# A change to a kernel

A Trainium2 kernel in raw Bass. Each change is traced through the code before it is run; then its result is given, and at the end why.

## The inputs

From the reference program:

~~~python
D_MODEL = 1024
BATCH = 1
SEQ = 256
DEPTH = 1
NORM_EPS = 1e-6
L2_EPS = 1e-6
ROPE_THETA = 500000.0
NEG_INF = -1e30
GDN_HEADS = 8
GDN_DK = 128
GDN_DV = 128
GDN_CONV = 4
GDN_CHUNK = 64
NSA_HEADS = 8
NSA_GROUPS = 2
NSA_REP = NSA_HEADS // NSA_GROUPS
NSA_DK = 128
NSA_DV = 128
ROT_DIM = NSA_DK // 4
CMP_LEN = 32
CMP_STRIDE = 16
SEL_LEN = 64
SEL_TOPK = 16
WINDOW = 512
Q_BLOCK = 128
SEL_FORCE = 1e4
MEM_LEN = 256
XATTN_HEADS = 4
XATTN_DH = 128
N_EXPERTS = 32
TOP_K = 4
D_EXPERT = D_MODEL
SWIGLU_LIMIT = 7.0
SWIGLU_ALPHA = 1.702
MOE_BLOCK = 256
IN_WIDTHS = (
    GDN_HEADS * GDN_DK,
    GDN_HEADS * GDN_DK,
    GDN_HEADS * GDN_DV,
    GDN_HEADS * GDN_DV,
    GDN_HEADS,
    GDN_HEADS,
    NSA_HEADS * NSA_DK,
    NSA_GROUPS * NSA_DK,
    NSA_GROUPS * NSA_DV,
    NSA_GROUPS * NSA_DK,
    NSA_GROUPS * NSA_DV,
    NSA_GROUPS * NSA_DK,
    NSA_GROUPS * NSA_DV,
    NSA_HEADS * 3,
    D_MODEL,
    D_MODEL,
)
D_IN = sum(IN_WIDTHS)
~~~

The reference program's inputs, by name, type and shape:

~~~text
x: float32 [1, 256, 1024]
mem: float32 [1, 256, 1024]
attn_norm_g: float32 [1, 1024]
w_in: float32 [1, 1024, 8744]
gdn_conv_w: float32 [1, 4, 3072]
gdn_a_log: float32 [1, 8]
gdn_dt_bias: float32 [1, 8]
gdn_norm_g: float32 [1, 128]
cmp_pe_k: float32 [1, 32, 128]
cmp_w1_k: float32 [1, 4096, 128]
cmp_w2_k: float32 [1, 128, 128]
cmp_pe_v: float32 [1, 32, 128]
cmp_w1_v: float32 [1, 4096, 128]
cmp_w2_v: float32 [1, 128, 128]
w_branch_a: float32 [1, 1024, 1024]
w_branch_b: float32 [1, 1024, 1024]
w_mix_out: float32 [1, 1024, 1024]
xattn_norm_g: float32 [1, 1024]
mem_norm_g: float32 [1, 1024]
xattn_w_q: float32 [1, 1024, 512]
xattn_w_kv: float32 [1, 1024, 1024]
xattn_w_o: float32 [1, 512, 1024]
ffn_norm_g: float32 [1, 1024]
router_w: float32 [1, 1024, 32]
router_b: float32 [1, 32]
w_gate_up: float32 [1, 32, 1024, 2048]
b_gate_up: float32 [1, 32, 2048]
w_down: float32 [1, 32, 1024, 1024]
b_down: float32 [1, 32, 1024]
final_norm_g: float32 [1024]
~~~

## The kernel

This version passes the check below. Parts that the changes do not touch are left out, as marked.

~~~python
import math
import numpy as np
import concourse.bass as bass
from concourse import mybir
from contextlib import ExitStack
P = 128
D = 1024
KT = D // P
SEQ = 256
TT = SEQ // P
HEADS = 8
GROUPS = 2
REP = HEADS // GROUPS
DH = 128
CONV = 4
ROT = 32
CMP_LEN, CMP_STRIDE = 32, 16
NCMP = (SEQ - CMP_LEN) // CMP_STRIDE + 1
XH = 4
NE = 32
TOPK = 4
CAP = 64
# ... lines 23 to 29 stand in the diff
C_NQ = C_B + 2 * HEADS
C_KC = C_NQ + D
KV = GROUPS * DH
C_VC, C_KS, C_VS, C_KW, C_VW = (C_KC + KV * i for i in range(1, 6))
C_NG = C_KC + 6 * KV
C_MA = C_NG + 3 * HEADS
C_MB = C_MA + D
# ... lines 37 to 44 left out
SLOT = 256
RING = 4
def constants():
# ... lines 48 to 55 left out
    lv = np.zeros((P, LEVELS * P), np.float32)
# ... lines 57 to 76 left out
    return c, lv, r
def build(nc, a, dbg=None):
    f32, bf16, i32 = mybir.dt.float32, mybir.dt.bfloat16, mybir.dt.int32
    ALU, ACT, AX = mybir.AluOpType, mybir.ActivationFunctionType, mybir.AxisListType
    def cols(w, c0, k=KT, n=SLOT):
        return w[:, c0:c0 + n].rearrange("(k p) n -> p k n", p=P)
    w_in = a["w_in"]
    chunks = [cols(w_in, c) for c in range(0, 4 * D, SLOT)]
# ... lines 85 to 101 stand in the diff
    chunks += [cols(a["w_branch_b"], c) for c in range(0, D, SLOT)]
    N_MIX = len(chunks)
    chunks += [cols(a["w_mix_out"], c) for c in range(0, D, SLOT)]
    N_XQ = len(chunks)
    chunks += [cols(a["xattn_w_q"], c) for c in range(0, XH * DH, SLOT)]
# ... lines 107 to 112 stand in the diff
            return ctx.enter_context(nc.sbuf_tensor(name, shape, dt))
        def sem(name):
            return ctx.enter_context(nc.semaphore(name))
        EXPERT = KT * 2 * D + KT * D
        early = sb("early", [P, EXPERT])
        at = {"early": 0, "mid": 0}
        def part(region, name, *dims, rows=P):
# ... lines 120 to 131 left out
        hT = sb("hT", [P, KT, SEQ])
# ... lines 133 to 135 left out
        big = sb("big", [P, 32, SEQ])
        mb = sb("mb", [P, KT, SEQ])
        xkT = sb("xkT", [P, XH, SEQ])
        xv = sb("xv", [P, TT, XH * DH])
        colsA = sb("colsA", [P, P])
        colsB = sb("colsB", [P, 2 * CMP_LEN + 1])
        bspl = sb("bspl", [3 * NE, 3 * D], bf16)[:, :]
# ... lines 143 to 152 left out
        STAGE = 2 * P + 2 * TT * D
        MT_END = STAGE + KT * SEQ
# ... lines 155 to 157 left out
        mT = E(KT, SEQ)
# ... lines 159 to 180 left out
        oaT = E(HEADS, SEQ)
        at["early"] = 0
        obT = E(HEADS, SEQ)
# ... lines 184 to 187 left out
        blk = E(2, CMP_LEN, GROUPS * NCMP)
        S = [E(REP, SEQ) for _ in range(2)]
        PT = [E(TT, REP, SEQ) for _ in range(2)]
        PcT = E(HEADS, SEQ, rows=NCMP)
        w2 = E(2, DH)
        ccT = E(GROUPS * NCMP)
        vc = E(GROUPS, DH, rows=NCMP)
        s1, s1g = E(2, GROUPS * NCMP), E(2, GROUPS * NCMP)
# ... lines 196 to 199 left out
        yaT, mixT = big[:, 8:16, :], big[:, 16:24, :]
# ... lines 201 to 204 left out
        S2 = [big[:, 8 + 4 * i:12 + 4 * i, :] for i in range(2)]
        PTx = tiles(16, TT, XH, SEQ)
        xqT, xoT = big[:, 24:28, :], big[:, 28:32, :]
        names = """c_in rope_in rows_in x_in mem_in wba_in ab_in w2_in rt_in gbrow_in bias_in fg_in out_out
        cols_tr cols_ok sq_n rinv_n xn_n tr_n hT_n
        ba_mm ba_sig sp_lin sp_exp gc_ok gc_exp tp_ok tp_tr tk_ok pads
        proj_done proj_taken conv_ok sig_ok mul_ok
        lv_in sq_ok ss_mm rinv_g qk_ok bc_mm dd_ok ed_ok tab_ok pre_mm qkm_ok kd_ok vt_mm vb_ok u0_ok qd_ok t0_mm t0_ok lt_ok m1_mm m1_ok c_mm tu_ok
# ... lines 213 to 219 stand in the diff
        s = {n: sem(n) for n in names}
        ring_in = [sem(f"ring_in{i}") for i in range(RING)]
        gu_in = [sem(f"gu_in{k}") for k in range(KT)]
        dn_in = [sem(f"dn_in{k}") for k in range(KT)]
        psum = ctx.enter_context(nc.psum_tensor("psum", [P, 8 * 512], f32))
        PB = [psum[:, 512 * i:512 * (i + 1)] for i in range(8)]
        def flat2(v):
            return v.rearrange("p a b -> p (a b)")
# ... lines 228 to 233 left out
        def rw(slot):
            return ring[:, slot, :].rearrange("p (k n) -> p k n", k=KT)
# ... lines 236 to 244 left out
        hTt = M(4, P)
        ys = M(512)
        bselb = M(CAP)
# ... lines 248 to 256 stand in the diff
        mbf = mb[:, :, :].rearrange("p a b -> p (a b)")
        at["rt"] = 0
        def RT(*dims):
            return part(mbf, "rt", *dims)
        PASSES = SEQ // CAP
        NT = PASSES * NE + 2
        lg, lw, msk, oh, eqm, cand, gate = (RT(TT, NE) for _ in range(7))
# ... lines 264 to 269 left out
        wd = early[:, KT * 2 * D:EXPERT].rearrange("p (k n) -> p k n", k=KT)
# ... lines 271 to 281 left out
        def _(sp):
            sp.dma_start(X[:, :, :], a["x"].rearrange("o (t p) d -> p (o t) d", p=P)).then_inc(s["x_in"], 16)
            sp.dma_start(C[:, :], a["tab"]).then_inc(s["c_in"], 16)
            sp.dma_start(memx, a["mem"].rearrange("o (t p) d -> p (o t) d", p=P)).then_inc(s["mem_in"], 16)
            for n, src in enumerate(chunks):
                if n >= RING:
                    sp.wait_ge(s["proj_done"], n - RING + 1)
                k = src.shape[1]
                dst = ring[:, n % RING, 0:k * src.shape[2]].rearrange("p (k n) -> p k n", k=k)
                sp.dma_start(dst, src).then_inc(ring_in[n % RING], 16)
                if n == RING:
                    sp.dma_start(levels, a["levels"]).then_inc(s["lv_in"], 16)
                    sp.dma_start(R[:, :], a["rope"]).then_inc(s["rope_in"], 16)
                if n == N_VS:
                    sp.wait_ge(s["oa_ok"], 4)
                    sp.dma_start(w2[:, 0, :], a["cmp_w2_k"]).then_inc(s["w2_in"], 16)
                    sp.dma_start(w2[:, 1, :], a["cmp_w2_v"]).then_inc(s["w2_in"], 16)
# ... lines 299 to 315 stand in the diff
                    sp.dma_start(wg[:, k, :], a["w_gate_up"][bass.ds(e, 1), k * P:(k + 1) * P, :].rearrange("o p n -> (o p) n")).then_inc(gu_in[k], 16)
                for k in range(KT):
                    sp.wait_ge(s["dn_used"], n * KT + (k + 1 - KT))
                    sp.dma_start(wd[:, k, :], a["w_down"][bass.ds(e, 1), k * P:(k + 1) * P, :].rearrange("o p n -> (o p) n")).then_inc(dn_in[k], 16)
            with sp.Fori(1, NE) as e:
                expert(e, e)
            sp.wait_ge(s["pass_ok"], 1)
            many = sp.value_load(npass[0:1, 0:1], min_val=0, max_val=SEQ)
# ... lines 324 to 327 left out
            sp.wait_ge(s["fin_ok"], 1)
            sp.dma_start(a["out"].rearrange("o (t p) d -> p (o t) d", p=P), X[:, :, :]).then_inc(s["out_out"], 16)
            if dbg:
                for name, ap in dbg(scope):
                    sp.dma_start(a["dbg_" + name], ap).then_inc(s["out_out"], 16)
                sp.wait_ge(s["out_out"], 16 * (1 + len(dbg(scope))))
            else:
                sp.wait_ge(s["out_out"], 16)
        @block.tensor
        def _(pe):
            def mm(out, lhsT, rhs, start=True, stop=True):
                return pe.matmul(out, lhsT, rhs, start=start, stop=stop)
# ... lines 340 to 342 left out
            def norm_T(n):
                src = x3n if n == 3 else Xn if n < 2 else x2n
# ... lines 345 to 364 left out
            def chunk(slot, nth, turn, src, tok=False, tiles=2, half=None, kt=KT):
                bank = PB[slot % 2]
                if half in (None, 0):
                    pe.wait_ge(ring_in[slot], nth)
                    pe.wait_ge(s["proj_taken"], turn)
# ... lines 370 to 378 left out
                if half in (None, 1):
                    last.then_inc(s["proj_done"], 1)
            def chunk_n(n, src, **kw):
                chunk(n % RING, 16 * (n // RING + 1), n + 1, src, **kw)
            with pe.Fori(0, 3) as it:
                for j in range(RING):
                    chunk(j, 16 * it + 16, 4 * it + (j + 1), hT)
            norm_T(1)
            pe.wait_ge(s["tp_ok"], 1)
            pe.wait_ge(s["hT_n"], 8)
            for q in range(4):
                for t in range(TT):
# ... lines 391 to 406 stand in the diff
                if i >= 2:
                    pe.wait_ge(s["rinv_g"], i - 1)
                mm(PB[4 + i % 2], ones, flat2(sq[i % 2])).then_inc(s["ss_mm"], 1)
# ... lines 410 to 416 stand in the diff
                        pe.wait_ge(s["qk_ok"], HEADS)
                        pe.wait_ge(s["rinv_g"], HEADS)
                    elif b >= 2:
                        pe.wait_ge(s["oa_ok"], b - 1)
                    for h in range(2):
                        for t in range(TT):
                            m, k, q = slice((2 * h + t) * P, (2 * h + t + 1) * P), HEADS + 2 * b + h, 2 * b + h
                            f = slice(t * P, (t + 1) * P)
# ... lines 425 to 434 left out
            def after(b, part):
                B = b % 2
                if part == 0:
                    pe.wait_ge(s["tu_ok"], 6 * b + 6)
# ... lines 439 to 466 left out
                else:
                    pe.wait_ge(s["sqo_ok"], b + 1)
                    mm(PB[7], ones, flat2(sqo)).then_inc(s["so_mm"], 1)
            def side(b, gap):
                if b and gap < 5:
                    after(b - 1, gap)
# ... lines 473 to 488 stand in the diff
                    if lv > 1:
                        pe.wait_ge(s["tu_ok"], 6 * b + lv - 1)
                    for m in range(4):
# ... lines 492 to 498 stand in the diff
                            mm(PB[3][:, m * P:(m + 1) * P], Um[B][:, m, :], M1s[:, m, :])
                    for m in range(4):
# ... lines 501 to 547 stand in the diff
                    pe.wait_ge(s["ct_ok"], r - 1)
                for i in range(2):
# ... lines 550 to 555 stand in the diff
                st = steps[i]
                w = st["n"] * P
                if i >= 2:
                    pe.wait_ge(s["sc_read"], i - 1)
                for h in range(REP):
                    o = 2 * (i % 2) * 512 + h * w
                    last = mm(psum[:, 1024 + o:1024 + o + w], st["q"](h), st["k"](h)[:, 0:w])
                last.then_inc(s["sc_mm"], 1)
            def turned(i):
                st = steps[i]
# ... lines 566 to 571 stand in the diff
                last.then_inc(s["tp_mm"], 1)
            scores(0)
            for g in range(GROUPS):
                for j in range(4):
# ... lines 576 to 600 stand in the diff
            pe.wait_ge(s["hT_n"], 12)
            for n in range(N_XQ, N_XO):
                chunk_n(n, hT)
            pe.wait_ge(s["proj_taken"], N_XO + 2)
# ... lines 605 to 615 left out
            pe.wait_ge(s["pv_ok"], 6)
# ... lines 617 to 650 left out
            def down(t, e):
# ... lines 652 to 658 left out
                for k in range(KT):
                    pe.wait_ge(dn_in[k], 32 * t + 16 * (e + 1))
# ... lines 661 to 688 left out
            pe.wait_ge(s["prep_ok"], 1)
# ... lines 690 to 697 left out
        def _(act):
            def fn(out, in_, f=ACT.Copy, **kw):
                return act.activation(out, in_, f, **kw)
            def norm(n, src, junk):
                for t in range(TT):
                    fn(junk[:, t, :], src[:, t, :], ACT.Square, accum_out=stat[:, n, 0, t:t + 1])
                act.drain()
# ... lines 705 to 707 left out
                act.drain()
                fn(stat[:, n, 2, :], stat[:, n, 1, :], ACT.Exp, scale=-0.5).then_inc(s["rinv_n"], 1)
            act.sem_inc(s["proj_taken"], 2)
# ... lines 711 to 715 left out
            fn(gates[:, :, :], PB[7][:, 0:TT * 3 * HEADS].rearrange("p (t n) -> p t n", t=TT), ACT.Sigmoid).then_inc(s["ba_sig"], 1)
# ... lines 717 to 720 left out
            act.drain()
# ... lines 722 to 729 left out
            with act.Fori(0, 3) as it:
                for j in range(RING):
                    act.wait_ge(s["proj_done"], 4 * it + (j + 1))
                    act.wait_ge(s["conv_ok"], 4 * it + (j + 1))
                    fn(raw[:, j % 2, :, CONV - 1:], PB[j % 2].rearrange("p (a b) -> p a b", b=SEQ)).then_inc(s["proj_taken"], 1)
                    act.wait_ge(s["conv_ok"], 4 * it + (j + 3))
                    fn(csg[:, j % 2, :], cy[:, j % 2, :], ACT.Sigmoid).then_inc(s["sig_ok"], 1)
            act.preload_act_table_set("natural_log_exp_and_others")
# ... lines 738 to 750 stand in the diff
                    act.wait_ge(s["qk_ok"], i - 1)
                fn(flat2(lnr[i % 2]), PB[4 + i % 2], ACT.Ln, bias=eps)
                act.drain()
                fn(lnr[i % 2], lnr[i % 2], ACT.Exp, scale=-0.5).then_inc(s["rinv_g"], 1)
# ... lines 755 to 762 stand in the diff
                    fn(flat2(u), PB[5]).then_inc(s["u_ok"], 1)
                elif part == 1:
                    act.wait_ge(s["s_mm"], b + 1)
                    fn(flat2(S1), PB[7][:, 0:SEQ]).then_inc(s["s_ok"], 1)
                elif part == 3:
                    act.wait_ge(s["o_mm"], b + 1)
                    fn(flat2(sqo), PB[5], ACT.Square).then_inc(s["sqo_ok"], 1)
                elif part == 4:
                    act.wait_ge(s["so_mm"], b + 1)
# ... lines 772 to 822 stand in the diff
                w = st["n"] * P
                for h in range(REP):
# ... lines 825 to 833 left out
            for g in range(GROUPS):
                for j in range(4):
# ... lines 836 to 850 stand in the diff
                act.wait_ge(s["proj_done"], n + 1)
                i = 2 * (n - N_XQ)
                fn(xqT[:, i:i + 2, :].rearrange("p a b -> p (a b)"), PB[n % 2]).then_inc(s["proj_taken"], 1)
# ... lines 854 to 857 left out
            for h in range(0, XH, 2):
                act.wait_ge(s["pv_mm"], 5 + h // 2)
                fn(xoT[:, h:h + 2, :].rearrange("p a b -> p (a b)"), PB[h // 2]).then_inc(s["pv_ok"], 1)
            act.wait_ge(s["proj_taken"], N_END + 2)
# ... lines 862 to 864 left out
            def experts(t):
                act.wait_ge(s["pgt_mm"], t + 1)
                fn(PGT.rearrange("p a b c -> p (a b c)"), PB[2]).then_inc(s["pgt_ok"], 1)
                for e in range(2):
                    act.wait_ge(s["act_g"], 2 * t + (e + 1))
                    fn(sg, gg, ACT.Sigmoid, scale=ALPHA).then_inc(s["act_s"], 1)
# ... lines 871 to 885 left out
        def _(dve):
            dr = dve.drain
            def tt(out, a0, a1, op):
                return dve.tensor_tensor(out, a0, a1, op)
# ... lines 890 to 902 left out
            def norm_out(n, dst):
                for b in range(4):
                    dve.wait_ge(s["tr_n"], 4 * n + b + 1)
                    gcol = {0: gain(0), 1: gain(2), 2: gain(1), 3: gain(3)}[n]
                    tt(dst[:, 2 * b:2 * b + 2, :], PB[2 + b].rearrange("p (a b) -> p a b", b=SEQ), bc(gcol[:, 2 * b:2 * b + 2], SEQ), ALU.mult).then_inc(s["hT_n"], 1)
# ... lines 908 to 934 left out
            with dve.Fori(0, 3) as it:
                for j in range(RING):
                    dve.wait_ge(s["proj_taken"], 4 * it + (j + 3))
# ... lines 938 to 953 left out
            for i in range(HEADS):
# ... lines 955 to 962 left out
                if i < 4:
                    stt(f, f, SCALE, flat2(lnr[i % 2]), ALU.mult, ALU.mult).then_inc(s["qk_ok"], 1)
                else:
                    tt(f, f, flat2(lnr[i % 2]), ALU.mult).then_inc(s["qk_ok"], 1)
# ... lines 967 to 969 left out
                tt(flat2(EDB[:, i, :, :]), flat2(EDm[:, i, :, :]), PB[2 + i % 2][:, SEQ:2 * SEQ], ALU.mult).then_inc(s["tab_ok"], 1)
            def before(b, part):
                B = b % 2
                e = slice(2 * b, 2 * b + 2)
                if part == 0:
                    dve.wait_ge(s["pre_mm"], b + 1)
                    tt(flat2(AT[B]), EDB[:, e, :, :].rearrange("p a b c -> p (a b c)"), PB[5], ALU.mult)
                    tt(flat2(QKm[B]), EDm[:, e, :, :].rearrange("p a b c -> p (a b c)"), PB[6], ALU.mult).then_inc(s["qkm_ok"], 1)
# ... lines 978 to 991 left out
                elif part == 3:
                    dr()
                    tt(Um[B], mid(ident, 4), dd, ALU.subtract).then_inc(s["u0_ok"], 1)
                elif part == 4:
                    tt(qd[B], cT[:, e, P:SEQ], eG[:, e, :], ALU.mult).then_inc(s["qd_ok"], 1)
            def after(b, part):
                if part == 0:
                    dve.wait_ge(s["u_mm"], b + 1)
                    dve.tensor_copy(flat2(wT), PB[6][:, 0:SEQ]).then_inc(s["w_ok"], 1)
                elif part == 2:
                    dve.wait_ge(s["ws_mm"], b + 1)
                    tt(vn, u[:, 1:4:2, :], PB[6][:, 0:SEQ].rearrange("p (a b) -> p a b", b=P), ALU.subtract).then_inc(s["vn_ok"], 1)
                elif part == 4:
                    dve.wait_ge(s["lno_ok"], b + 1)
                    tt(flat2(oaT[:, 2 * b:2 * b + 2, :]), flat2(lno), PB[5], ALU.mult).then_inc(s["oa_ok"], 1)
# ... lines 1007 to 1009 left out
            for b in range(HEADS // 2):
                B = b % 2
                for lv in range(1, LEVELS):
                    for half in range(2):
                        gap = 2 * lv - 2 + half
                        if half:
                            dve.wait_ge(s["c_mm"], 6 * b + lv)
                            if lv < LEVELS - 1:
                                tt(flat2(Tm), flat2(Tm), PB[3], ALU.subtract)
                            tt(flat2(Um[B]), flat2(Um[B]), PB[4], ALU.subtract).then_inc(s["tu_ok"], 1)
                        if b and gap < 5:
                            after(b - 1, gap)
                        if b < 3 and gap >= 7:
# ... lines 1023 to 1029 stand in the diff
                    for half in range(2):
                        l = slice(half * CMP_STRIDE, (half + 1) * CMP_STRIDE)
                        pe_cols = colsB[:, CMP_LEN * v + half * CMP_STRIDE:CMP_LEN * v + (half + 1) * CMP_STRIDE]
                        last = tt(blk[:, v, l, g * NCMP:(g + 1) * NCMP], win[:, :, half:half + NCMP], bc(pe_cols, NCMP), ALU.add)
                last.then_inc(s["blk_ok"], 1)
            dve.wait_ge(s["zsig"], 1)
            tt(zs, zs, big[:, 0:8, :], ALU.mult)
            dr()
# ... lines 1038 to 1044 stand in the diff
            for r in range(6):
                i = 8 + 2 * r if r < 4 else 20 + 2 * (r - 4)
                src = big[0:ROT, i:i + 2, :]
                dst = qr[0:ROT, 2 * r:2 * r + 2, :] if r < 4 else src
                dve.wait_ge(s["rope_mm"], r + 1)
                tt(rt1, src, mid(cos, 2), ALU.mult)
                tt(rt2, PB[2 + r % 2][0:ROT, :].rearrange("p (a b) -> p a b", b=SEQ), mid(sin, 2), ALU.mult)
                dr()
                tt(dst, rt1, rt2, ALU.add).then_inc(s["rope_ok"], 1)
# ... lines 1054 to 1063 left out
            tt(sc2, sc2, bc(r1, NCMP), ALU.subtract).then_inc(s["cs_max"], 1)
# ... lines 1065 to 1077 left out
            tt(sc2, sc2, bc(r2, NCMP), ALU.mult).then_inc(s["cs_ok"], 1)
            def maxima(i):
# ... lines 1080 to 1085 left out
                src = psum[:, o:o + REP * w].rearrange("p (a b) -> p a b", b=w)
                dst = st["S"][:, :, 0:w]
                if i < 8:
                    m = C[:, K_CAUSAL - (n - 1) * P:K_CAUSAL + P]
                    stt(dst, src, SCALE, mid(m, REP), ALU.mult, ALU.add).then_inc(s["sc_read"], 1)
                else:
                    ts(dst, src, SCALE, ALU.mult).then_inc(s["sc_read"], 1)
# ... lines 1093 to 1096 left out
            def weights(i):
                st = steps[i]
                dst = st["S"][:, :, 0:st["n"] * P]
# ... lines 1100 to 1102 left out
                dr()
                if st["gate"] is not None:
                    tt(r, r, st["gate"][:, :, 0], ALU.mult)
                    dr()
                tt(dst, dst, bc(r, st["n"] * P), ALU.mult).then_inc(s["pn_ok"], 1)
            maxima(0)
            for i in range(8):
# ... lines 1110 to 1120 stand in the diff
                    v = X[:, :, (n - n0) * SLOT:(n - n0 + 1) * SLOT]
                    tt(v, v, PB[n % 2].rearrange("p (a b) -> p a b", b=SLOT), ALU.add).then_inc(s["proj_taken"], 1)
            residual(N_MIX, N_XQ)
            scale_rows(2, X, x2n)
            norm_out(2, hT)
# ... lines 1126 to 1154 left out
            tt(lw, lg, bc(m1, NE), ALU.subtract).then_inc(s["lg_sub"], 1)
            dr().then_inc(s["lg_ok"], 1)
# ... lines 1157 to 1232 left out
            dr().then_inc(s["fin_acc"], 1)
# ... lines 1234 to 1239 left out
        def _(pool):
            def tt(out, a0, a1, op=ALU.mult):
                return pool.tensor_tensor(out, a0, a1, op)
# ... lines 1243 to 1249 left out
            pool.dma_start(w_ba, cols(w_in, C_B, n=2 * HEADS)).then_inc(s["wba_in"], 16)
            pool.dma_start(w_ng, cols(w_in, C_NG, n=3 * HEADS)).then_inc(s["wba_in"], 16)
# ... lines 1252 to 1259 left out
            pool.drain()
            for i in range(HEADS):
# ... lines 1262 to 1264 left out
                tt(flat2(sq[i % 2]), f, f).then_inc(s["sq_ok"], 1)
            pool.wait_ge(s["lv_in"], 16)
            for b in range(HEADS // 2):
                pool.wait_ge(s["u0_ok"], b + 1)
                for lv in range(1, LEVELS):
                    if lv > 1 or b:
                        pool.wait_ge(s["m1_mm"], 6 * b + lv - 1)
# ... lines 1272 to 1291 stand in the diff
          "b_gate_up", "w_down", "b_down"]
_ROWS = ("attn_norm_g", "xattn_norm_g", "mem_norm_g", "ffn_norm_g", "gdn_a_log", "gdn_dt_bias", "gdn_norm_g", "router_b")
def kernel(**inputs):
# ... lines 1295 to 1307 left out
~~~

## The check

Each version is built for the chip and then run in the instruction-level simulator with its race detector on. The run must end, and the outputs must be finite and agree with the reference within bounds. A version can fail by a data race, a semaphore race, a deadlock, NaN or inf, wrong values, a read of memory that it has not written, or a refusal by the build. The simulator fills memory that was never written with NaN and refuses most reads of bytes that still belong to an earlier tile. The race detector takes semaphore waits and drains, with what follows from them, as order. Queue order serves between TensorE's matmuls and transposes, except in the row-tile case below; on another engine it does not order a compute instruction's write after an earlier compute instruction's read, whatever the distance. It also counts as data races, when nothing orders them, two engines on one PSUM bank and 32-partition quadrant, reads included; two matmuls from different row tiles of one tiling mode into one bank and quadrant; and two Pool instructions in which different Q7 cores both read or both write the same 16 partitions, the cores being counted from each operand's start partition. A wait on an engine's compute instruction covers its earlier compute instructions. Most reads of SBUF or PSUM bytes last written under another tensor's name are refused, padding included.

## Change 1, to the kernel above

~~~diff
--- before.py
+++ after.py
@@ -23,7 +23,6 @@
 EPS = 1e-6
 NEG = -1e30
 LIMIT, ALPHA = 7.0, 1.702
-FILL = (3, 5)
 LEVELS = 7
 SCALE = DH ** -0.5
 C_B = 4 * D
@@ -85,17 +84,16 @@
     chunks += [cols(w_in, C_NQ + c) for c in range(0, D, SLOT)]
     chunks += [cols(w_in, c) for c in (C_KC, C_VC, C_KS, C_KW)]
     chunks += [cols(w_in, C_MA + c) for c in range(0, D, SLOT)]
-    N_LOOP = len(chunks)
-    N_MB = len(chunks)
-    chunks += [cols(w_in, C_MB + c) for c in range(0, D, SLOT)]
+    N_XKV = len(chunks)
+    chunks += [cols(a["xattn_w_kv"], c) for c in range(0, 2 * XH * DH, SLOT)]
     N_VS = len(chunks)
     chunks += [cols(w_in, c) for c in (C_VS, C_VW)]
-    N_XKV = len(chunks)
-    chunks += [cols(a["xattn_w_kv"], c) for c in range(0, 2 * XH * DH, SLOT)]
     N_W1 = len(chunks)
     for w in (a["cmp_w1_k"], a["cmp_w1_v"]):
         v = w.rearrange("(l d) f -> d l f", d=DH)
         chunks += [v[:, l:l + CMP_LEN // 2, :] for l in (0, CMP_LEN // 2)]
+    N_MB = len(chunks)
+    chunks += [cols(w_in, C_MB + c) for c in range(0, D, SLOT)]
     N_BA = len(chunks)
     chunks += [cols(a["w_branch_a"], c) for c in range(0, D, SLOT)]
     N_BB = len(chunks)
@@ -107,6 +105,21 @@
     N_XO = len(chunks)
     chunks += [cols(a["xattn_w_o"], c) for c in range(0, D, SLOT)]
     N_END = len(chunks)
+    N_Z = 4 * D // SLOT - 4
+    fillers = [*range(N_Z, N_VS), *range(N_MB, N_BB)]
+    PRODUCTS = 2 * KT
+    table_goal = [8 * (i + 1) for i in range(HEADS)]
+    first_goal = [table_goal[-1] + 6, table_goal[-1] + 12]
+    start_goal = [first_goal[1] + 50 * b + 2 for b in range(HEADS // 2)]
+    gap_goal = [[start_goal[b] + 8 * (g // 2) + (3, 8)[g % 2] for g in range(2 * LEVELS - 2)] for b in range(HEADS // 2)]
+    tail_goal = [gap_goal[-1][-1] + 6 * (i + 1) for i in range(5)]
+    delta_goal = PRODUCTS * (N_VS - N_Z)
+    w1_goal, w2_goal = delta_goal + 4, delta_goal + 8
+    rope_goal = [w2_goal + 2 * (i + 1) for i in range(6)]
+    cs_goal = rope_goal[-1] + 20
+    ct_goal = [cs_goal + 2 * (i + 1) for i in range(4)]
+    step_goal = [[ct_goal[-1] + 9 * i + 5, ct_goal[-1] + 9 * i + 9] for i in range(8)]
+    all_goal = PRODUCTS * len(fillers)
     ctx = ExitStack()
     with ctx:
         def sb(name, shape, dt=f32):
@@ -213,7 +226,7 @@
         u_mm u_ok w_ok s_mm s_ok ws_mm vn_ok o_mm sqo_ok so_mm lno_ok oa_ok
         blk_ok w1_act w2_mm w2_ok qcopy rope_mm rope_ok
         sc_mm sc_read mx_ok ex_ok pn_ok tp_mm tp_taken cs_mm cs_max cs_exp cs_ok ct_mm ct_ok pv_mm pv_ok
-        zsig z_ok mixed
+        zsig z_ok mb_ok mixed
         lg_mm lg_sub lg_exp lg_ok rk_mm pass_ok prep_ok
         pg_ok gat_mm xg_ok pgt_mm pgt_ok gu_taken act_g act_s h_ok ht_mm ht_ok y_ok scat acc_ok gu_used dn_used
         bsel_ok fin_acc fin_r fin_ok""".split()
@@ -248,9 +261,8 @@
         assert at["mid"] <= 32 * SEQ
         rflat = ring[:, :, :].rearrange("p a b -> p (a b)")
         B3 = 3 * NE
-        DN0 = KT * 2 * D
-        btmp = early[0:B3, DN0:DN0 + 3 * D]
-        bmid = early[0:B3, DN0 + 3 * D:DN0 + 3 * D + 3 * D // 2].bitcast(bf16)
+        bt0 = MT_END + 2 * TT * KV
+        btmp, bmid = early[0:B3, bt0:bt0 + D], early[0:B3, bt0 + D:bt0 + D + D // 2].bitcast(bf16)
         fgb = rflat[:, 0:D]
         bselv = bselb.bitcast(bf16)
         rb = small[0:1, 0:NE]
@@ -299,17 +311,13 @@
                     sp.dma_start(w_rt[:, :, :], a["router_w"].rearrange("(k p) n -> p k n", p=P)).then_inc(s["rt_in"], 16)
                     sp.dma_start(rb, a["router_b"]).then_inc(s["rt_in"], 16)
             sp.wait_ge(s["pv_ok"], 4)
-            sp.wait_ge(s["mixed"], 1)
-            for i in range(3):
-                sp.dma_start(btmp[i * NE:(i + 1) * NE, 0:2 * D], a["b_gate_up"]).then_inc(s["bias_in"], 16)
-                sp.dma_start(btmp[i * NE:(i + 1) * NE, 2 * D:3 * D], a["b_down"]).then_inc(s["bias_in"], 16)
+            sp.wait_ge(s["mixed"], 4)
             for k in range(KT):
                 sp.dma_start(wg[:, k, :], a["w_gate_up"][0, k * P:(k + 1) * P, :]).then_inc(gu_in[k], 16)
+            for k in range(KT):
+                sp.dma_start(wd[:, k, :], a["w_down"][0, k * P:(k + 1) * P, :]).then_inc(dn_in[k], 16)
             sp.wait_ge(s["proj_done"], N_END)
             sp.dma_start(fgb, a["final_norm_g"].rearrange("(o d) -> o d", o=1).to_broadcast([P, D])).then_inc(s["fg_in"], 16)
-            sp.wait_ge(s["prep_ok"], 1)
-            for k in range(KT):
-                sp.dma_start(wd[:, k, :], a["w_down"][0, k * P:(k + 1) * P, :]).then_inc(dn_in[k], 16)
             def expert(n, e):
                 for k in range(KT):
                     sp.wait_ge(s["gu_used"], n * KT + (k + 1 - KT))
@@ -391,16 +399,24 @@
                     last = tr(PB[6][:, (q * TT + t) * HEADS:(q * TT + t + 1) * HEADS], TP[:, q, t * P:(t + 1) * P])
             last.then_inc(s["tp_tr"], 1)
             filled = [0]
-            def fill(count):
-                for j in range(filled[0], min(filled[0] + count, 2 * KT * (N_LOOP - 12))):
-                    n, i, k = 12 + j // (2 * KT), j // KT % 2, j % KT
+            def fill(goal):
+                goal = min(goal, all_goal)
+                for j in range(filled[0], goal):
+                    n, i, k = fillers[j // PRODUCTS], j // KT % 2, j % KT
                     if (i, k) == (0, 0):
                         pe.wait_ge(ring_in[n % RING], 16 * (n // RING + 1))
                         pe.wait_ge(s["proj_taken"], n + 1)
-                    last = mm(PB[n % 2][:, i * SEQ:(i + 1) * SEQ], rw(n % RING)[:, k, i * P:(i + 1) * P], hT[:, k, :], k == 0, k == KT - 1)
+                        if n == N_BA:
+                            pe.wait_ge(s["z_ok"], 1)
+                    out = PB[n % 2][:, i * SEQ:(i + 1) * SEQ]
+                    src = mT if N_XKV <= n < N_VS else oaT if n >= N_BA else hT
+                    if N_XKV + 2 <= n < N_VS:
+                        last = mm(out, src[:, k, i * P:(i + 1) * P], rw(n % RING)[:, k, :], k == 0, k == KT - 1)
+                    else:
+                        last = mm(out, rw(n % RING)[:, k, i * P:(i + 1) * P], src[:, k, :], k == 0, k == KT - 1)
                     if (i, k) == (1, KT - 1):
                         last.then_inc(s["proj_done"], 1)
-                filled[0] += count
+                filled[0] = max(filled[0], goal)
             pe.wait_ge(s["gbrow_in"], 16 * HEADS)
             for i in range(HEADS):
                 pe.wait_ge(s["sq_ok"], i + 1)
@@ -410,7 +426,7 @@
                 if i >= 2:
                     pe.wait_ge(s["tab_ok"], i - 1)
                 mm(PB[2 + i % 2], C[0:1, K_ONES:K_ONES + P], GBrow[0:1, i, :]).then_inc(s["bc_mm"], 1)
-                fill(8)
+                fill(table_goal[i])
             def before(b, part):
                 if part == 0:
                     if b == 0:
@@ -473,16 +489,16 @@
                 if b < 3 and gap in (6, 8):
                     before(b + 1, (gap - 6) // 2)
             before(0, 0)
-            fill(6)
+            fill(first_goal[0])
             before(0, 1)
-            fill(6)
+            fill(first_goal[1])
             for b in range(HEADS // 2):
                 B = b % 2
                 pe.wait_ge(s["u0_ok"], b + 1)
                 for m in range(4):
                     last = tr(PB[2][:, m * P:(m + 1) * P], Um[B][:, m, :])
                 last.then_inc(s["t0_mm"], 1)
-                fill(2)
+                fill(start_goal[b])
                 pe.wait_ge(s["t0_ok"], b + 1)
                 for lv in range(1, LEVELS):
                     pe.wait_ge(s["lt_ok"], 6 * b + lv)
@@ -492,7 +508,7 @@
                         last = mm(PB[2][:, m * P:(m + 1) * P], LT[:, m, :], Tm[:, m, :])
                     last.then_inc(s["m1_mm"], 1)
                     side(b, 2 * lv - 2)
-                    fill(FILL[0])
+                    fill(gap_goal[b][2 * lv - 2])
                     pe.wait_ge(s["m1_ok"], 6 * b + lv)
                     if lv < LEVELS - 1:
                         for m in range(4):
@@ -501,47 +517,47 @@
                         last = mm(PB[4][:, m * P:(m + 1) * P], M1s[:, m, :], Um[B][:, m, :])
                     last.then_inc(s["c_mm"], 1)
                     side(b, 2 * lv - 1)
-                    fill(FILL[1])
+                    fill(gap_goal[b][2 * lv - 1])
             for part in range(5):
                 after(3, part)
-                fill(3)
-            fill(16 * N_LOOP)
-            for n in range(N_MB, N_VS):
-                chunk_n(n, hT)
-            for n in range(N_VS, N_XKV):
+                fill(tail_goal[part])
+            fill(delta_goal)
+            for n in range(N_VS, N_W1):
                 chunk_n(n, hT, tok=True)
-            for n in range(N_XKV, N_W1):
-                chunk_n(n, mT, tok=n >= N_XKV + 2)
+            pe.wait_ge(s["oa_ok"], 4)
+            pe.wait_ge(s["tu_ok"], 6 * 4)
             for v in range(2):
+                pe.wait_ge(s["blk_ok"], v + 1)
                 for l in range(CMP_LEN):
                     n = N_W1 + 2 * v + l // 16
                     if l % 16 == 0:
                         pe.wait_ge(ring_in[n % RING], 16 * (n // RING + 1))
-                        if l == 0:
-                            pe.wait_ge(s["proj_taken"], n + 1)
-                            pe.wait_ge(s["blk_ok"], v + 1)
                     w = ring[:, n % RING, (l % 16) * P:(l % 16 + 1) * P]
-                    last = mm(PB[v][:, 0:GROUPS * NCMP], w, blk[:, v, l, :], l == 0, l == CMP_LEN - 1)
+                    last = mm(PB[4 + v][:, 0:GROUPS * NCMP], w, blk[:, v, l, :], l == 0, l == CMP_LEN - 1)
                     if l % 16 == 15:
                         last.then_inc(s["proj_done"], 1)
+            fill(w1_goal)
             pe.wait_ge(s["w1_act"], 2)
             pe.wait_ge(s["w2_in"], 32)
-            mm(PB[0][:, 0:GROUPS * NCMP], w2[:, 0, :], s1[:, 0, :])
+            mm(PB[4][:, 0:GROUPS * NCMP], w2[:, 0, :], s1[:, 0, :])
             for g in range(GROUPS):
-                last = mm(PB[0][0:NCMP, 64 + g * DH:64 + (g + 1) * DH], s1[:, 1, g * NCMP:(g + 1) * NCMP], w2[:, 1, :])
+                last = mm(PB[4][0:NCMP, 64 + g * DH:64 + (g + 1) * DH], s1[:, 1, g * NCMP:(g + 1) * NCMP], w2[:, 1, :])
             last.then_inc(s["w2_mm"], 1)
+            fill(w2_goal)
             pe.wait_ge(s["rope_in"], 16)
             for r in range(6):
                 if r >= 2:
                     pe.wait_ge(s["rope_ok"], r - 1)
                 src = big[0:ROT, 8 + 2 * r:10 + 2 * r, :] if r < 4 else big[0:ROT, 20 + 2 * (r - 4):22 + 2 * (r - 4), :]
                 mm(PB[2 + r % 2][0:ROT, :], R[:, R_ROT:R_ROT + ROT], src.rearrange("p a b -> p (a b)")).then_inc(s["rope_mm"], 1)
+                fill(rope_goal[r])
             pe.wait_ge(s["w2_ok"], 1)
             for t in range(TT):
                 for h in range(HEADS):
                     g = h // REP
                     last = mm(PB[4][:, (t * HEADS + h) * 16:(t * HEADS + h) * 16 + NCMP], big[:, 8 + h, t * P:(t + 1) * P], ccT[:, g * NCMP:(g + 1) * NCMP])
             last.then_inc(s["cs_mm"], 1)
+            fill(cs_goal)
             pe.wait_ge(s["cs_ok"], 1)
             for r in range(4):
                 if r >= 2:
@@ -550,6 +566,7 @@
                     for t in range(TT):
                         last = tr(PB[6 + r % 2][0:NCMP, i * SEQ + t * P:i * SEQ + (t + 1) * P], sc[:, t, 2 * r + i, :])
                 last.then_inc(s["ct_mm"], 1)
+                fill(ct_goal[r])
             pe.wait_ge(s["ct_ok"], 4)
             pe.wait_ge(s["rope_ok"], 6)
             def scores(i):
@@ -566,6 +583,8 @@
                 pe.wait_ge(s["pn_ok"], i + 1)
                 if i:
                     pe.wait_ge(s["tp_taken"], i)
+                if i == 4:
+                    pe.wait_ge(s["pv_ok"], 2)
                 for kt in range(st["n"]):
                     for h in range(REP):
                         last = tr(PB[6 + kt][:, h * P:(h + 1) * P], st["S"][:, h, kt * P:(kt + 1) * P])
@@ -576,25 +595,23 @@
                     i = 4 * g + j
                     if i < 7:
                         scores(i + 1)
+                    fill(step_goal[i][0])
                     turned(i)
+                    fill(step_goal[i][1])
                 pe.wait_ge(s["tp_taken"], 4 * g + 4)
-                if g:
-                    pe.wait_ge(s["pv_ok"], 2)
                 for h in range(REP):
-                    o = PB[h // 2][:, (h % 2) * SEQ:(h % 2 + 1) * SEQ]
+                    o = PB[6 + h // 2][:, (h % 2) * SEQ:(h % 2 + 1) * SEQ]
                     mm(o, vc[:, g, :], PcT[:, g * REP + h, :], True, False)
                     for br in range(2):
                         mm(o, vtok[:, br, 0, g * DH:(g + 1) * DH], PT[br][:, 0, h, :], False, False)
                         last = mm(o[:, P:SEQ], vtok[:, br, 1, g * DH:(g + 1) * DH], PT[br][:, 1, h, P:SEQ], False, br == 1)
                     if h % 2:
                         last.then_inc(s["pv_mm"], 1)
+            fill(all_goal)
             pe.wait_ge(s["pv_ok"], 4)
-            pe.wait_ge(s["z_ok"], 1)
-            for n in range(N_BA, N_BB):
-                chunk_n(n, oaT)
             for n in range(N_BB, N_MIX):
                 chunk_n(n, obT)
-            pe.wait_ge(s["mixed"], 1)
+            pe.wait_ge(s["mixed"], 4)
             for n in range(N_MIX, N_XQ):
                 chunk_n(n, mixT, tok=True)
             norm_T(2)
@@ -738,13 +755,28 @@
             act.wait_ge(s["mem_in"], 16)
             act.wait_ge(s["tr_n"], 4)
             norm(1, memx, Xn)
-            taken = iter(range(12, N_LOOP))
-            def out(count=1):
-                for _ in range(count):
-                    n = next(taken, None)
-                    if n is not None:
-                        act.wait_ge(s["proj_done"], n + 1)
-                        fn(flat2(big[:, 2 * (n - 12):2 * (n - 12) + 2, :]), PB[n % 2]).then_inc(s["proj_taken"], 1)
+            drained = [0]
+            def out(goal):
+                while PRODUCTS * (drained[0] + 1) <= min(goal, all_goal):
+                    n = fillers[drained[0]]
+                    act.wait_ge(s["proj_done"], n + 1)
+                    if n < N_XKV:
+                        i = 2 * (n - N_Z)
+                        fn(flat2(big[:, i:i + 2, :]), PB[n % 2]).then_inc(s["proj_taken"], 1)
+                    elif n < N_XKV + 2:
+                        act.wait_ge(s["qd_ok"], 4)
+                        i = 2 * (n - N_XKV)
+                        fn(flat2(xkT[:, i:i + 2, :]), PB[n % 2]).then_inc(s["proj_taken"], 1)
+                    elif n < N_VS:
+                        i = SLOT * (n - N_XKV - 2)
+                        fn(xv[:, :, i:i + SLOT], PB[n % 2].rearrange("p (a b) -> p a b", b=SLOT)).then_inc(s["proj_taken"], 1)
+                    elif n < N_BA:
+                        i = 2 * (n - N_MB)
+                        fn(flat2(mb[:, i:i + 2, :]), PB[n % 2]).then_inc(s["proj_taken"], 1)
+                    else:
+                        i = 2 * (n - N_BA)
+                        fn(flat2(yaT[:, i:i + 2, :]), PB[n % 2]).then_inc(s["proj_taken"], 1)
+                    drained[0] += 1
             for i in range(HEADS):
                 act.wait_ge(s["ss_mm"], i + 1)
                 if i >= 2:
@@ -755,8 +787,7 @@
                 act.wait_ge(s["dd_ok"], i + 1)
                 fn(EDm[:, i, :, :], ddh[i % 2], ACT.Exp)
                 fn(eG[:, i, :], PB[2 + i % 2][:, P:SEQ], ACT.Exp).then_inc(s["ed_ok"], 1)
-                if i % 2:
-                    out()
+                out(table_goal[i])
             def after(b, part):
                 if part == 0:
                     act.wait_ge(s["u_mm"], b + 1)
@@ -772,51 +803,45 @@
                     fn(flat2(lno), PB[7], ACT.Ln, scale=1.0 / DH, bias=eps)
                     act.drain()
                     fn(lno, lno, ACT.Exp, scale=-0.5).then_inc(s["lno_ok"], 1)
+            out(first_goal[1])
             for b in range(HEADS // 2):
                 act.wait_ge(s["t0_mm"], b + 1)
                 fn(flat2(Tm), PB[2]).then_inc(s["t0_ok"], 1)
+                out(start_goal[b])
                 for lv in range(1, LEVELS):
                     act.wait_ge(s["m1_mm"], 6 * b + lv)
                     fn(flat2(M1s), PB[2]).then_inc(s["m1_ok"], 1)
                     if b and 2 * lv - 2 < 5:
                         after(b - 1, 2 * lv - 2)
-                    if lv % 2 == 0:
-                        out()
+                    out(gap_goal[b][2 * lv - 2])
                     if b and 2 * lv - 1 < 5:
                         after(b - 1, 2 * lv - 1)
+                    out(gap_goal[b][2 * lv - 1])
             for part in range(5):
                 after(3, part)
-            out(N_LOOP)
+                out(tail_goal[part])
+            out(delta_goal)
             act.preload_act_table(ACT.Sigmoid)
-            for n in range(N_MB, N_VS):
-                act.wait_ge(s["proj_done"], n + 1)
-                i = 2 * (n - N_MB)
-                fn(mb[:, i:i + 2, :].rearrange("p a b -> p (a b)"), PB[n % 2], ACT.Sigmoid).then_inc(s["proj_taken"], 1)
-            fn(big[:, 24:32, :], big[:, 24:32, :], ACT.Sigmoid)
             act.wait_ge(s["oa_ok"], 4)
             fn(zs, big[:, 0:8, :], ACT.Sigmoid).then_inc(s["zsig"], 1)
-            for n in range(N_VS, N_XKV):
+            for n in range(N_VS, N_W1):
                 act.wait_ge(s["proj_done"], n + 1)
                 fn(vtok[:, n - N_VS, :, :].rearrange("p a b -> p (a b)"), PB[n % 2]).then_inc(s["proj_taken"], 1)
-            for n in range(N_XKV, N_W1):
-                act.wait_ge(s["proj_done"], n + 1)
-                i = n - N_XKV
-                if i < 2:
-                    fn(xkT[:, 2 * i:2 * i + 2, :].rearrange("p a b -> p (a b)"), PB[n % 2]).then_inc(s["proj_taken"], 1)
-                else:
-                    fn(xv[:, :, (i - 2) * SLOT:(i - 1) * SLOT], PB[n % 2].rearrange("p (a b) -> p a b", b=SLOT)).then_inc(s["proj_taken"], 1)
+            fn(big[:, 24:32, :], big[:, 24:32, :], ACT.Sigmoid)
             for v in range(2):
                 act.wait_ge(s["proj_done"], N_W1 + 2 * v + 2)
-                fn(s1g[:, v, :], PB[v][:, 0:GROUPS * NCMP], ACT.Sigmoid).then_inc(s["proj_taken"], 2)
+                fn(s1g[:, v, :], PB[4 + v][:, 0:GROUPS * NCMP], ACT.Sigmoid).then_inc(s["proj_taken"], 2)
             act.preload_act_table_set("natural_log_exp_and_others")
             act.wait_ge(s["w2_mm"], 1)
-            fn(ccT, PB[0][:, 0:GROUPS * NCMP])
-            fn(vc, PB[0][0:NCMP, 64:64 + KV].rearrange("p (a b) -> p a b", b=DH)).then_inc(s["w2_ok"], 1)
+            fn(ccT, PB[4][:, 0:GROUPS * NCMP])
+            fn(vc, PB[4][0:NCMP, 64:64 + KV].rearrange("p (a b) -> p a b", b=DH)).then_inc(s["w2_ok"], 1)
+            out(cs_goal)
             act.wait_ge(s["cs_max"], 1)
             fn(sc, sc, ACT.Exp).then_inc(s["cs_exp"], 1)
             for r in range(4):
                 act.wait_ge(s["ct_mm"], r + 1)
                 fn(PcT[:, 2 * r:2 * r + 2, :].rearrange("p a b -> p (a b)"), PB[6 + r % 2][0:NCMP, :]).then_inc(s["ct_ok"], 1)
+                out(ct_goal[r])
             def exps(i):
                 st = steps[i]
                 act.wait_ge(s["mx_ok"], i + 1)
@@ -836,15 +861,16 @@
                     i = 4 * g + j
                     if i < 7:
                         exps(i + 1)
+                    out(step_goal[i][0])
                     turned(i)
+                    out(step_goal[i][1])
                 for h in range(0, REP, 2):
                     act.wait_ge(s["pv_mm"], 2 * g + h // 2 + 1)
-                    fn(obT[:, g * REP + h:g * REP + h + 2, :].rearrange("p a b -> p (a b)"), PB[h // 2]).then_inc(s["pv_ok"], 1)
-            for n in range(N_BA, N_MIX):
-                act.wait_ge(s["proj_done"], n + 1)
-                i = 2 * ((n - N_BA) % 4)
-                dst = yaT if n < N_BB else mixT
-                fn(dst[:, i:i + 2, :].rearrange("p a b -> p (a b)"), PB[n % 2]).then_inc(s["proj_taken"], 1)
+                    fn(obT[:, g * REP + h:g * REP + h + 2, :].rearrange("p a b -> p (a b)"), PB[6 + h // 2]).then_inc(s["pv_ok"], 1)
+            out(all_goal)
+            act.preload_act_table(ACT.Sigmoid)
+            fn(mb[:, :, :], mb[:, :, :], ACT.Sigmoid).then_inc(s["mb_ok"], 1)
+            act.preload_act_table_set("natural_log_exp_and_others")
             act.wait_ge(s["proj_taken"], N_XQ + 2)
             norm(2, X, x2n)
             for n in range(N_XQ, N_XO):
@@ -1023,7 +1049,7 @@
                             before(b + 1, gap - 7)
             for part in range(5):
                 after(3, part)
-            dve.wait_ge(s["proj_taken"], N_LOOP + 2)
+            dve.wait_ge(s["proj_taken"], N_XKV + 2)
             for v in range(2):
                 for g in range(GROUPS):
                     win = big[:, 16 + 2 * v + g, :].rearrange("p (m b) -> p b m", b=CMP_STRIDE)
@@ -1038,7 +1064,7 @@
             stt(flat2(oaT), flat2(oaT), colsB[:, 2 * CMP_LEN:2 * CMP_LEN + 1], flat2(zs), ALU.mult, ALU.mult).then_inc(s["z_ok"], 1)
             for v in range(2):
                 dve.wait_ge(s["proj_taken"], N_W1 + 2 * v + 4)
-                tt(s1[:, v, :], s1g[:, v, :], PB[v][:, 0:GROUPS * NCMP], ALU.mult).then_inc(s["w1_act"], 1)
+                tt(s1[:, v, :], s1g[:, v, :], PB[4 + v][:, 0:GROUPS * NCMP], ALU.mult).then_inc(s["w1_act"], 1)
             dve.wait_ge(s["qcopy"], 1)
             dve.wait_ge(s["rope_in"], 16)
             cos, sin = R[:, R_COS:R_COS + SEQ], R[:, R_SIN:R_SIN + SEQ]
@@ -1110,11 +1136,15 @@
                 if i < 7:
                     maxima(i + 1)
                 weights(i)
-            dve.wait_ge(s["proj_taken"], N_MIX + 2)
+            dve.wait_ge(s["mb_ok"], 1)
             tt(yaT, yaT, big[:, 24:32, :], ALU.mult)
-            tt(mixT, mixT, mb[:, :, :], ALU.mult)
-            dr()
-            tt(mixT, mixT, yaT, ALU.add).then_inc(s["mixed"], 1)
+            dve.wait_ge(s["proj_taken"], N_BB + 2)
+            for n in range(N_BB, N_MIX):
+                f = slice(2 * (n - N_BB), 2 * (n - N_BB) + 2)
+                dve.wait_ge(s["proj_done"], n + 1)
+                tt(flat2(mixT[:, f, :]), flat2(mb[:, f, :]), PB[n % 2], ALU.mult).then_inc(s["proj_taken"], 1)
+                dr()
+                tt(mixT[:, f, :], mixT[:, f, :], yaT[:, f, :], ALU.add).then_inc(s["mixed"], 1)
             def residual(n0, n1):
                 for n in range(n0, n1):
                     dve.wait_ge(s["proj_done"], n + 1)
@@ -1272,20 +1302,28 @@
                     m = levels[:, lv * P:(lv + 1) * P]
                     tt(LT, AT[b % 2], m.unsqueeze(1).to_broadcast([P, 4, P])).then_inc(s["lt_ok"], 1)
             pool.wait_ge(s["oa_ok"], 4)
-            pool.wait_ge(s["proj_taken"], N_LOOP + 2)
+            pool.wait_ge(s["proj_taken"], N_XKV + 2)
             pool.tensor_copy(qr, big[:, 8:16, :]).then_inc(s["qcopy"], 1)
-            pool.wait_ge(s["bias_in"], 16 * 6)
-            pool.tensor_copy(bspl, btmp)
-            pool.drain()
-            tt(btmp, btmp, bspl, ALU.subtract)
-            pool.drain()
-            pool.tensor_copy(bmid, btmp)
-            pool.drain()
-            tt(btmp, btmp, bmid, ALU.subtract)
-            pool.drain()
-            pool.tensor_copy(bspl[NE:2 * NE, :], bmid[NE:2 * NE, :])
-            pool.drain()
-            pool.tensor_copy(bspl[2 * NE:3 * NE, :], btmp[2 * NE:3 * NE, :]).then_inc(s["prep_ok"], 1)
+            pool.wait_ge(s["w1_act"], 2)
+            for c in range(3):
+                src = a["b_gate_up"][:, c * D:(c + 1) * D] if c < 2 else a["b_down"]
+                bs = bspl[:, c * D:(c + 1) * D]
+                for i in range(3):
+                    pool.dma_start(btmp[i * NE:(i + 1) * NE, :], src).then_inc(s["bias_in"], 16)
+                pool.wait_ge(s["bias_in"], 48 * (c + 1))
+                pool.tensor_copy(bs, btmp)
+                pool.drain()
+                tt(btmp, btmp, bs, ALU.subtract)
+                pool.drain()
+                pool.tensor_copy(bmid, btmp)
+                pool.drain()
+                tt(btmp, btmp, bmid, ALU.subtract)
+                pool.drain()
+                pool.tensor_copy(bs[NE:2 * NE, :], bmid[NE:2 * NE, :])
+                pool.drain()
+                pool.tensor_copy(bs[2 * NE:3 * NE, :], btmp[2 * NE:3 * NE, :])
+                pool.drain()
+            pool.drain().then_inc(s["prep_ok"], 1)
 _DEPTH = ["attn_norm_g", "w_in", "gdn_conv_w", "gdn_a_log", "gdn_dt_bias", "gdn_norm_g", "cmp_pe_k", "cmp_w1_k",
           "cmp_w2_k", "cmp_pe_v", "cmp_w1_v", "cmp_w2_v", "w_branch_a", "w_branch_b", "w_mix_out", "xattn_norm_g",
           "mem_norm_g", "xattn_w_q", "xattn_w_kv", "xattn_w_o", "ffn_norm_g", "router_w", "router_b", "w_gate_up",
~~~

### Trace

1. Diff inventory.
 - Constants: `FILL` goes. Chunk order becomes z/q/kv/MA, then `N_XKV`, `N_VS`, `N_W1`, `N_MB`, `N_BA`, `N_BB`. New goal tables and `fillers`.
 - Semaphores: `mb_ok` is added, and `mixed` now counts to 4.
 - `btmp`/`bmid` move from offset `KT * 2 * D` of `early` to `bt0`, with width D and D/2.
 - SP: bias loads removed; `mixed` wait is 4; `wd` load follows `wg` at once; the `prep_ok` wait is removed.
 - PE: `fill(goal)` handles xkv, mb and branch-a chunks. W1 and w2 products move to PB4/PB5, and pv products to PB6/PB7.
 - ACT: `out(goal)` drains all fillers; mb gets one late sigmoid.
 - DVE: waits renumbered, and the mix is done per chunk from PSUM.
 - Pool: the bias split runs in three rounds with its own DMAs, after `w1_act`.

2. Chunk numbers. 4D/256 = 16 chunks (0-15), NQ 16-19, KC..KW 20-23, MA 24-27. So `N_XKV`=28, `N_VS`=32, `N_W1`=34, `N_MB`=38, `N_BA`=42, `N_BB`=46, `N_MIX`=50, `N_XQ`=54. `N_Z`=12, and `fillers` is 12-31 plus 38-45: 28 chunks, `all_goal`=448, `delta_goal`=320. PE completes chunks in the order 12-31, 32, 33, 34-37, 38-45, 46-49, provided no goal passes 320 before chunk 32. The largest earlier goal is `tail_goal[4]` = 276+30 = 306. The order of `proj_done` matches the order in which SP loads.

3. Bank turns. `proj_taken` starts at 2, so `n + 1` means chunk n-2 is drained. At n=12 it needs 13. After chunk 33 the count is 36; W1 adds 2 twice, giving 40. Chunk 38 waits for 39 and chunk 39 for 40, both met. After chunk 45 it is 48, which is the DVE wait `N_BB + 2`. Chunk 48 needs 49, raised by DVE's own multiply of chunk 46. These counts close.

4. Can ACT and PE block each other? For chunk 28 ACT runs `act.wait_ge(s["qd_ok"], 4)` once the goal reaches 272. `gap_goal[3][10]` = 228+40+3 = 271 and `[3][11]` = 276, so the wait sits at block 3, gap 11. DVE raises the fourth `qd_ok` in `before(3, 4)` at block 2, gap 11, so it is already coming. SP's `oa_ok` 4 wait at n=32 holds back chunk 33 only, while PE reaches `after(3, 4)` with chunks up to 31. Chunk 42 waits for `z_ok`, which DVE gives before `w1_act`; it starts at j=384, inside the steps. No cycle appears.

5. PB4/PB5 for W1. DVE last reads PB4 for `tu_ok` 24 and PB5 for `oa_ok` 4; PE has `pe.wait_ge(s["oa_ok"], 4)` and `pe.wait_ge(s["tu_ok"], 6 * 4)`. ACT's sigmoid reads PB[4+v], and DVE waits `N_W1 + 2 * v + 4` (38, 40) before reading it too. The w2 product into PB4 waits `w1_act` 2; the cs scores into PB4 wait `w2_ok`. Ordered.

6. PB6/PB7 for pv. `tp_taken` 4g+4 comes before the matmuls. Group 1's first transpose comes at i=4, which now has `pe.wait_ge(s["pv_ok"], 2)`. ACT drains pv of group 0 before its i=4 work, so this neither races nor hangs.

7. mb in place: is the ACT sigmoid ordered after ACT's own copies of chunks 38-41? PE's chunk 43 waits `proj_taken` 44, which covers copy 41, and ACT waits `proj_done` for 43 and later. That chain closes it. DVE waits `mb_ok` before reading mb. `yaT` (big 8-15) is first written when a goal reaches 400, at i=3, after `rope_ok` 6 and the cs products; the steps' query operands are in left-out lines. What xkT and xv share with other names is also left out.

8. Bias staging address. STAGE = 256 + 4096 = 4352, MT_END = 4352 + 2048 = 6400, bt0 = 6400 + 2·2·256 = 7424. `btmp` is columns 7424-8447 and `bmid` 8448-8959, partitions 0-95. Pool waits `w1_act` 2 first, by which time PE has finished all reads of `blk`, so an overlap with blk there would be covered.

9. What overwrites these columns later? `wd` is `early[:, KT * 2 * D:EXPERT]`, i.e. from 16384. With `EXPERT = KT * 2 * D + KT * D`, the gate/up weights `wg` take 0-16383 (its own definition is left out, but the size and the start of `wd` leave that room). Row block k covers 2048k to 2048k+2047: k=3 is 6144-8191, k=4 is 8192-10239. Both cover the staging bytes. The old place at 16384 lay in `wd`, and the removed `sp.wait_ge(s["prep_ok"], 1)` stood before the `wd` load.

10. Is there still an order between Pool's split and SP's `wg` load? SP's waits before it are `pv_ok` 4 and `mixed` 4. `mixed` comes from DVE after `mb_ok`, `proj_taken` 48 and `proj_done` 47-50. `pv_ok` comes from ACT after `pv_mm`. Pool's last increment before the split is `qcopy`; within the split only the bias DMAs raise `bias_in`, and `prep_ok` comes at the very end. Printed waits on `prep_ok`: one, in PE at `pe.wait_ge(s["prep_ok"], 1)`, after the xattn stage and the `down` definition.

11. Could a left-out line wait on `prep_ok` or `bias_in` before `mixed`? In the version before, the bias DMAs were issued only after `sp.wait_ge(s["mixed"], 1)`, and that version ended. Such an unchanged wait upstream of `mixed` would have hung it. So no chain runs from Pool's split to `mixed` or `pv_ok`.

12. Follow the accesses. Round c=2 has a DMA of `b_down` into `btmp`, then `pool.tensor_copy(bs, btmp)`, subtracts in place and the final copy of rows 64-95. SP's DMA of `wg[:, 3, :]` and `wg[:, 4, :]` writes the same columns with nothing ordering the two. Pool may well finish early in time, but separate engines are ordered only by semaphores, and the detector counts waits and drains rather than elapsed time. It also touches round 0 and 1 accesses, for the same reason.

13. Remaining places. Pool's plain DMAs have equal dtypes. Each round's reload of `btmp` follows a `pool.drain()`, and the cumulative wait 48·(c+1) is reached only when all three loads land. In DVE's mix, `dr()` separates multiply and add; PB[n%2] is read under `proj_done`, and chunk n+2 waits for its `proj_taken`. These look ordered.

14. Weighing. Counts, banks and the wait graph hold, so a hang is not indicated. The moved staging inside the `wg` range, with the only `prep_ok` wait on SP deleted, leaves Pool's accesses and the expert-0 weight DMA unordered on every schedule. The forecast is a data race on `early`, columns 7424-8959.

Verdict before the run: it fails with a data race (chance of passing: 6 in 100).

### Result

The version failed with a data race.

~~~text
RaceCondition: Single-core race (core 0)
WRITE(early) without proper synchronization with prior op READ(early) which is Pool instruction #92, but this WRITE is only synchronized with Pool instructions through #65. The current op is SDMA packets on HWDGE queue of SP (qSPDynamicHW) engines 0,1,2,3,4,5,6,7,8,9,10,11,12,13,14,15 (#69 on engine 0).
Prior Instruction I-4730 :  PL TensorCopy out=[dt.bfloat16@bspl_set+198656:[[3072, 32], [1, 1024]]] in=[dt.float32@early_set+1580288:[[24576, 32], [1, 1024]]] 
Current Instruction I-183 :  SP DMACopy out=[dt.float32@early_set+6144:[[24576, 128], [1, 2048]]] in=[dt.float32@in_w_gate_up_set+786432:[[2048, 128], [1, 2048]]] queue=qSPDynamicHW mode=Copy oob_is_err=True cce_op=AluOpType.bypass single_packet=False ant_dge_precooked=True  update:S[gu_in3]+=16
~~~

## Trying a fix

Steps 9 to 12 found this: the write at column 6144 is expert 0's `wg[:, 3, :]`, and Pool #92 reads `btmp` at 7424 (1580288 = 64·24576 + 7424). SP knows Pool only through #65. The deleted `prep_ok` wait belongs before the `wg` loads.

~~~diff
--- before.py
+++ after.py
@@ -313,4 +313,5 @@
             sp.wait_ge(s["pv_ok"], 4)
             sp.wait_ge(s["mixed"], 4)
+            sp.wait_ge(s["prep_ok"], 1)
             for k in range(KT):
                 sp.dma_start(wg[:, k, :], a["w_gate_up"][0, k * P:(k + 1) * P, :]).then_inc(gu_in[k], 16)
~~~

`prep_ok` rises on a drain after every split round, and Pool has waited for each bias DMA, so both `wg` and `wd` loads follow all uses of `btmp` and `bmid`. Pool's split needs only `w1_act` and its own loads, and all ring chunks are issued earlier, so no cycle forms. The count and the space stay as they were. The remaining risk is a later hidden fault, likely in the earlier `wd` load or the unprinted regions. Chance of passing: 85 in 100.

The patched version passed the check.

The run confirms that the one wait ends the reported race and hangs nothing; it was not run on a chip. The patch cures the fault, keeping the moved staging. It orders more than the race needs: every `wg` and `wd` load waits, though the staging meets k=3 and k=4 alone; a wait before k=3 inside the `wg` loop is a narrower place, which was not run. "needs only `w1_act` and its own loads" omits Pool's earlier `oa_ok` and `proj_taken` waits; DVE raises that `oa_ok` and passes the same `proj_taken` wait before it raises `w1_act`, so no cycle follows from them.

## Why change 1 failed

The deciding rule, order by waits and drains, is the checker's. The Trainium skill's architecture page, "The Big Picture", also calls unsynchronised concurrent access a real hazard. Before the change, the `wg` loads and the staging had separate columns, and the wait that the change deleted kept `wd` behind Pool's split. A late Pool would corrupt biases or expert-0 weights on a chip; whether timing ever allows it was not run.

The trace in hindsight. The forecast was right, and by the reported cause: steps 8, 9, 11 and 12 hold. Step 10's list of SP's waits is incomplete: the chunk loop before them also waits for `proj_done`, up to 56 for the last chunk, 59. PE's printed wait on `prep_ok` comes after those chunks, so the conclusion stands. Step 4's "chunk 33 only" is too narrow, since SP's `oa_ok` wait holds back every load after chunk 32; its conclusion also stands. Step 9 inferred the extent of `wg` from `EXPERT`, its definition being left out; the printed write offset 6144 and row pitch 24576 settle it for k=3. Step 11 argued about unseen waits from the earlier version's completion; the message, synchronised only through Pool #65 against #92, settles it. Steps 7 and 8 left doubts over hidden aliases; the patched version, which differs by one wait, settles them for the simulator only.

To carry over. When a scratch view moves inside a shared buffer, or a wait on its last user is deleted, recompute its column range and check that every later write into those columns follows the scratch user's last access through some chain of waits or drains.
